# First AdaLN and norm phase: PSUM layout of the shift sums, and the split of the modulation between the Scalar and Vector engines

A Trainium2 kernel in raw Bass, reviewed for correctness before it was run.

## The reference

~~~python
import jax, jax.numpy as jnp
from jax import lax
import numpy as np
D_MODEL = 1024
BATCH = 1
SEQ = 1024
DEPTH = 1
CHUNK = 64
HEAD_DIM = 64
NORM_EPS = 1e-6
SB_HEADS = 4
SB_BLOCK = 128
SWA_HEADS = 4
SWA_KV_HEADS = 2
SWA_GROUP = SWA_HEADS // SWA_KV_HEADS
SWA_WINDOW = 128
SWA_WINDOW_CHUNKS = SWA_WINDOW // CHUNK
GLA_HEADS = 4
GLA_DK = 64
GLA_DV = 128
GLA_GATE_RANK = 16
GLA_GATE_TAU = 16.0
SB_W = SB_HEADS * HEAD_DIM
SWA_QW = SWA_HEADS * HEAD_DIM
SWA_KVW = SWA_KV_HEADS * HEAD_DIM
GLA_KW = GLA_HEADS * GLA_DK
GLA_VW = GLA_HEADS * GLA_DV
MIX_W = SB_W + SWA_QW + GLA_VW
IN_SPLITS = (SB_W, SB_W, SB_W, SWA_QW, SWA_KVW, SWA_KVW, GLA_KW, GLA_KW, GLA_VW, GLA_VW, GLA_GATE_RANK)
IN_W = sum(IN_SPLITS)
PEER_HEADS = 8
PEER_KEYS = 128
PEER_EXPERTS = PEER_KEYS * PEER_KEYS
PEER_DQ = 256
PEER_TOPK = 16
PEER_TOKEN_BLOCK = 128
kernel_name = "hybrid_sb_swa_gla_peer_trunk"
F32 = jnp.float32
def rms_norm(x, gain):
    xf = x.astype(F32)
    y = xf * lax.rsqrt(jnp.mean(xf * xf, axis=-1, keepdims=True) + NORM_EPS)
    return (y * gain.astype(F32)).astype(x.dtype)
def alibi_slopes(n):
    return jnp.asarray(2.0 ** (-8.0 * np.arange(1, n + 1) / n), dtype=F32)
def stick_breaking_attention(q, k, v):
    B, S, H, d = q.shape
    scale = d ** -0.5
    outs = []
    for i in range(S // SB_BLOCK):
        q0, q1 = i * SB_BLOCK, (i + 1) * SB_BLOCK
        z = jnp.einsum('bthd,bshd->bhts', q[:, q0:q1], k[:, :q1], preferred_element_type=F32) * scale
        t_pos = q0 + jnp.arange(SB_BLOCK)[:, None]
        s_pos = jnp.arange(q1)[None, :]
        mask = s_pos < t_pos
        log_keep = jnp.where(mask, jax.nn.log_sigmoid(-z), 0.0)
        log_surv = lax.cumsum(log_keep, axis=3, reverse=True) - log_keep
        w = jnp.where(mask, jnp.exp(jax.nn.log_sigmoid(z) + log_surv), 0.0)
        outs.append(jnp.einsum('bhts,bshd->bthd', w.astype(v.dtype), v[:, :q1]))
    return jnp.concatenate(outs, axis=1)
def swa_sink_attention(q, k, v, g_q, g_k, sinks):
    B, S, _, d = q.shape
    nC = S // CHUNK
    L = SWA_WINDOW_CHUNKS * CHUNK
    q = rms_norm(q, g_q)
    k = rms_norm(k, g_k)
    qc = q.reshape(B, nC, CHUNK, SWA_KV_HEADS, SWA_GROUP, d)
    def band(x):
        xc = x.reshape(B, nC, CHUNK, SWA_KV_HEADS, d)
        parts = [jnp.pad(xc, ((0, 0), (o, 0), (0, 0), (0, 0), (0, 0)))[:, :nC]
                 for o in range(SWA_WINDOW_CHUNKS - 1, -1, -1)]
        return jnp.concatenate(parts, axis=2)
    kb, vb = band(k), band(v)
    logits = jnp.einsum('bnqhgd,bnkhd->bnhgqk', qc, kb, preferred_element_type=F32) * d ** -0.5
    qi = (SWA_WINDOW_CHUNKS - 1) * CHUNK + jnp.arange(CHUNK)
    kj = jnp.arange(L)
    dist = jnp.abs(qi[:, None] - kj[None, :]).astype(F32)
    slopes = alibi_slopes(SWA_HEADS).reshape(SWA_KV_HEADS, SWA_GROUP)
    bias = -slopes[:, :, None, None] * dist
    key_chunk = jnp.arange(nC)[:, None] - (SWA_WINDOW_CHUNKS - 1) + kj[None, :] // CHUNK
    valid = (key_chunk >= 0)[None, :, None, None, None, :]
    logits = jnp.where(valid, logits + bias, -jnp.inf)
    sink = jnp.broadcast_to(sinks.astype(F32).reshape(SWA_KV_HEADS, SWA_GROUP, 1, 1), logits.shape[:-1] + (1,))
    probs = jax.nn.softmax(jnp.concatenate([logits, sink], axis=-1), axis=-1)[..., :L]
    o = jnp.einsum('bnhgqk,bnkhd->bnqhgd', probs.astype(v.dtype), vb)
    return o.reshape(B, S, SWA_HEADS, d)
def gated_linear_attention(q, k, v, log_a):
    B, S, H, dk = q.shape
    dv = v.shape[-1]
    nC = S // CHUNK
    def chunks(x):
        return x.reshape(B, nC, CHUNK, H, x.shape[-1]).astype(F32)
    qc = chunks(q) * dk ** -0.5
    kc, vc = chunks(k), chunks(v)
    b = jnp.cumsum(chunks(log_a), axis=2)
    b_last = b[:, :, -1:]
    q_dec = qc * jnp.exp(b)
    k_inv = kc * jnp.exp(-b)
    k_end = kc * jnp.exp(b_last - b)
    causal = jnp.tril(jnp.ones((CHUNK, CHUNK), dtype=bool))
    a_intra = jnp.where(causal, jnp.einsum('bnthd,bnshd->bnhts', q_dec, k_inv), 0.0)
    o_intra = jnp.einsum('bnhts,bnshv->bnthv', a_intra, vc)
    chunk_decay = jnp.exp(b_last[:, :, 0])
    chunk_update = jnp.einsum('bnshd,bnshv->bnhdv', k_end, vc)
    def step(state, inp):
        decay, upd = inp
        return state * decay[..., None] + upd, state
    s0 = jnp.zeros((B, H, dk, dv), F32)
    _, s_prev = lax.scan(step, s0, (jnp.moveaxis(chunk_decay, 1, 0), jnp.moveaxis(chunk_update, 1, 0)))
    s_prev = jnp.moveaxis(s_prev, 0, 1)
    o_inter = jnp.einsum('bnthd,bnhdv->bnthv', q_dec, s_prev)
    return (o_intra + o_inter).reshape(B, S, H, dv).astype(v.dtype)
def hybrid_mixer(h, w_in, g_q, g_k, sinks, w_gla_a, b_gla_a, g_out, w_out):
    B, S, _ = h.shape
    proj = h @ w_in
    offsets = np.cumsum(IN_SPLITS)[:-1].tolist()
    (sb_q, sb_k, sb_v, swa_q, swa_k, swa_v,
     gla_q, gla_k, gla_v, gla_g, gla_lr) = jnp.split(proj, offsets, axis=-1)
    def heads(x, n):
        return x.reshape(B, S, n, -1)
    o_sb = stick_breaking_attention(heads(sb_q, SB_HEADS), heads(sb_k, SB_HEADS), heads(sb_v, SB_HEADS))
    o_swa = swa_sink_attention(heads(swa_q, SWA_HEADS), heads(swa_k, SWA_KV_HEADS),
                               heads(swa_v, SWA_KV_HEADS), g_q, g_k, sinks)
    log_a = jax.nn.log_sigmoid((gla_lr @ w_gla_a + b_gla_a).astype(F32)) / GLA_GATE_TAU
    o_gla = gated_linear_attention(heads(gla_q, GLA_HEADS), heads(gla_k, GLA_HEADS),
                                   heads(gla_v, GLA_HEADS), heads(log_a, GLA_HEADS))
    g_sb, g_swa, g_gla = jnp.split(g_out, [SB_W, SB_W + SWA_QW])
    o_sb = rms_norm(o_sb, g_sb.reshape(SB_HEADS, HEAD_DIM)).reshape(B, S, SB_W)
    o_swa = rms_norm(o_swa, g_swa.reshape(SWA_HEADS, HEAD_DIM)).reshape(B, S, SWA_QW)
    o_gla = rms_norm(o_gla, g_gla.reshape(GLA_HEADS, GLA_DV)).reshape(B, S, GLA_VW) * jax.nn.silu(gla_g)
    return jnp.concatenate([o_sb, o_swa, o_gla], axis=-1) @ w_out
def peer_block(hb, w_q, keys, u, v):
    T = hb.shape[0]
    K = PEER_TOPK
    q = (hb @ w_q).reshape(T, PEER_HEADS, 2, PEER_DQ // 2)
    s = jnp.einsum('thpd,pkd->thpk', q, keys, preferred_element_type=F32)
    top_s, top_i = lax.top_k(s, K)
    cand_s = (top_s[:, :, 0, :, None] + top_s[:, :, 1, None, :]).reshape(T, PEER_HEADS, K * K)
    cand_i = (top_i[:, :, 0, :, None] * PEER_KEYS + top_i[:, :, 1, None, :]).reshape(T, PEER_HEADS, K * K)
    best_s, pos = lax.top_k(cand_s, K)
    idx = jnp.take_along_axis(cand_i, pos, axis=-1)
    g = jax.nn.softmax(best_s, axis=-1)
    act = jax.nn.gelu(jnp.einsum('thkd,td->thk', u[idx], hb, preferred_element_type=F32), approximate=False)
    return jnp.einsum('thk,thkd->td', (g * act).astype(v.dtype), v[idx])
def peer_ffn(h, w_q, keys, u, v):
    B, S, D = h.shape
    hf = h.reshape(-1, PEER_TOKEN_BLOCK, D)
    y = lax.map(lambda hb: peer_block(hb, w_q, keys, u, v), hf)
    return y.reshape(B, S, D)
def setup_inputs(seed: int = 0) -> dict:
    key = jax.random.key(seed)
    ks = jax.random.split(key, 20)
    n = jax.random.normal
    L, D = DEPTH, D_MODEL
    return {
        "x": n(ks[0], (BATCH, SEQ, D), F32),
        "c": n(ks[1], (BATCH, D), F32),
        "w_ada": n(ks[2], (L, D, 6 * D), F32) * (0.3 * D ** -0.5),
        "b_ada": n(ks[3], (L, 6 * D), F32) * 0.01,
        "g_norm_mix": 1.0 + 0.02 * n(ks[4], (L, D), F32),
        "w_in": n(ks[5], (L, D, IN_W), F32) * D ** -0.5,
        "g_q": 1.0 + 0.02 * n(ks[6], (L, HEAD_DIM), F32),
        "g_k": 1.0 + 0.02 * n(ks[7], (L, HEAD_DIM), F32),
        "sinks": 0.5 * n(ks[8], (L, SWA_HEADS), F32),
        "w_gla_a": n(ks[9], (L, GLA_GATE_RANK, GLA_KW), F32) * GLA_GATE_RANK ** -0.5,
        "b_gla_a": 0.01 * n(ks[10], (L, GLA_KW), F32),
        "g_mix_out": 1.0 + 0.02 * n(ks[11], (L, MIX_W), F32),
        "w_out": n(ks[12], (L, MIX_W, D), F32) * MIX_W ** -0.5,
        "g_norm_ffn": 1.0 + 0.02 * n(ks[13], (L, D), F32),
        "w_peer_q": n(ks[14], (L, D, PEER_HEADS * PEER_DQ), F32) * D ** -0.5,
        "peer_keys": n(ks[15], (L, 2, PEER_KEYS, PEER_DQ // 2), F32) * (PEER_DQ // 2) ** -0.5,
        "peer_u": n(ks[16], (L, PEER_EXPERTS, D), F32) * D ** -0.5,
        "peer_v": n(ks[17], (L, PEER_EXPERTS, D), F32),
    }
def reference(x, c, w_ada, b_ada, g_norm_mix, w_in, g_q, g_k, sinks, w_gla_a, b_gla_a,
              g_mix_out, w_out, g_norm_ffn, w_peer_q, peer_keys, peer_u, peer_v):
    c_act = jax.nn.silu(c)
    for l in range(DEPTH):
        mod = (c_act @ w_ada[l] + b_ada[l])[:, None, :]
        shift1, scale1, gate1, shift2, scale2, gate2 = jnp.split(mod, 6, axis=-1)
        h = rms_norm(x, g_norm_mix[l]) * (1.0 + scale1) + shift1
        x = x + gate1 * hybrid_mixer(h, w_in[l], g_q[l], g_k[l], sinks[l], w_gla_a[l], b_gla_a[l],
                                     g_mix_out[l], w_out[l])
        h = rms_norm(x, g_norm_ffn[l]) * (1.0 + scale2) + shift2
        x = x + gate2 * peer_ffn(h, w_peer_q[l], peer_keys[l], peer_u[l], peer_v[l])
    return x
_drawn_inputs = setup_inputs
def setup_inputs(seed=0):
    import zlib
    import numpy as np
    out = dict(_drawn_inputs(seed))
    spreads = {}
    factors = {'b_ada': 3.414,
     'g_norm_mix': 6.988,
     'g_q': 8.0,
     'g_k': 8.0,
     'sinks': 8.0,
     'w_gla_a': 3.623,
     'b_gla_a': 64.0,
     'g_mix_out': 21.594,
     'g_norm_ffn': 26.198}
    for name, (base, spread) in spreads.items():
        noise = np.random.default_rng([zlib.crc32(name.encode()), seed]).standard_normal(out[name].shape)
        drawn = base * np.exp(spread * noise) if base else spread * noise
        out[name] = __import__('jax').numpy.asarray(drawn.astype(out[name].dtype))
    for name, factor in factors.items():
        out[name] = (out[name] * factor).astype(out[name].dtype)
    return out
~~~

## The kernel before

This version failed with a data race:

~~~text
PsumBankConflict: PSUM bank conflict (core 0): PE WRITE(mod_sums) and the earlier DVE READ(mod_sums) both use PSUM bank 6, partitions 0-31, and nothing orders them: the earlier instruction is DVE instruction #24 and engine PE is only synchronized with DVE instructions through #19. Two engines may not access one 2048-byte PSUM bank within the same 32-partition quadrant at the same time, reads included and whether or not their bytes overlap (here partitions 0-127 on DVE and 0-127 on PE): the bank is one single-ported RAM per partition and the hardware does not arbitrate. On trn2 the NEFF runs to completion and NRT reports TRAINIUM_NC_ERROR_TYPE_PSUM_COLLISION (NRT_EXEC_COMPLETED_WITH_ERR, code 1004), a colliding read can return corrupted data and a colliding Activation or DVE write is mostly dropped; measured for every pairing of a PE write, an Activation read or write and a DVE read or write in one block, clean across quadrants and across banks. Order the two with a semaphore wait, or put them on different banks. (neuron-cc's scheduler fences such pairs, in a pass concourse does not run; Tile serializes the accesses to each PSUM bank.)
Prior Instruction I-359 : DVE TensorTensor wait:S[mod_sums_ready]>=1 out=[dt.float32@shift_set:[[16, 128], [1, 4]]] in=[dt.float32@b_col_set:[[48, 128], [1, 4]], dt.float32@mod_sums_set:[[8, 128], [1, 4]]] op=AluOpType.subtract  update:S[ada_shift_ready]++1
[cut]
~~~

Parts that the change does not touch are left out, as marked.

~~~python
from contextlib import ExitStack
import numpy as np
import concourse.bass as bass
from concourse import mybir
F32 = mybir.dt.float32
F32R = mybir.dt.float32r
U32 = mybir.dt.uint32
ALU = mybir.AluOpType
ACT = mybir.ActivationFunctionType
AX = mybir.AxisListType
LINE = 512
P = 128
T = 1024
NT = T // P
D = 1024
KD = D // P
HALF = 512
EPS = 1e-6
HD = 64
H = 4
DV = 128
CHUNK = 64
NC = T // CHUNK
RANK = 16
TAU = 16.0
PH = 8
KEYS = 128
TOPK = 16
NEG = -1.0e30
SOFT_LINEAR = 30.0
NFM = 8
TMW = 256
NTM = 7
TM_SBV, TM_SWQ, TM_SWK, TM_SWV, TM_GV, TM_GG = 0, 256, 512, 640, 768, 1280
QKG = 6
SWA_ORDER = (0, 2, 1, 3)
NA = 4
NB_TILES = NT - NA
TA = NA * P
TBD = NB_TILES * P
PICKS = P * NA
class Steps:
    def __init__(self, eng, sem):
        self.eng, self.sem, self.n = eng, sem, 0
    def link(self, ins):
        self.n += 1
        ins.then_inc(self.sem, 1)
        self.eng.wait_ge(self.sem, self.n)
TAKEN = []
def recycle(nc):
    nc.clear_and_free_semaphores(list(TAKEN))
    TAKEN.clear()
    nc.all_engine_barrier()
EXP_AND_LN = 6
def load_exp_and_ln(nc):
    nc.scalar.add_instruction(mybir.InstLoadActFuncSet(
        name=nc.get_next_instruction_name(), engine=mybir.EngineType.Activation, ins=[], outs=[],
        act_func_set_id=EXP_AND_LN))
def allocators(nc, ctx):
    def sb(name, shape, dt=F32):
        return ctx.enter_context(nc.sbuf_tensor(name, shape, dt, align_bytes=LINE if dt is F32R else 32))
    def ps(name, shape, dt=F32):
        return ctx.enter_context(nc.psum_tensor(name, shape, dt))
    def sem(name):
        TAKEN.append(nc.alloc_semaphore(name))
        return TAKEN[-1]
    return sb, ps, sem
ON_SCALAR = 2
class Norm:
    def __init__(self, nc, ctx, k, src, which, hi, lo, tag):
        sb, ps, sem = allocators(nc, ctx)
        self.nc, self.k, self.src, self.which, self.hi, self.lo = nc, k, src, which, hi, lo
        self.x = sb(tag + "x", [P, NT, D])
        self.square = sb(tag + "square", [P, D])
        self.ssq = sb(tag + "ssq", [P, NT])
        self.std = sb(tag + "std", [P, NT])
        self.rstd = sb(tag + "rstd", [P, NT])
        self.eps = sb(tag + "eps", [P, 1])
        self.full = sb(tag + "full", [P, 2, KD, P])
        self.turned = ps(tag + "turned", [P, 2, KD, P])
        self.x_in = [sem(tag + f"x_in{n}") for n in range(NT)]
        (self.ssq_ready, self.std_ready, self.rstd_ready, self.normed, self.turned_ready, self.full_ready,
         self.hi_ready, self.lo_ready, self.eps_ready, self.part_ready) = map(
            sem, [tag + n for n in ("ssq_ready", "std_ready", "rstd_ready", "normed", "turned_ready", "full_ready",
                                    "hi_ready", "lo_ready", "eps_ready", "part_ready")])
    def columns(self, parts, n):
        per = NT // len(parts)
        return parts[n // per][:, :, n % per * P:(n % per + 1) * P]
    def load(self, sp, n):
        sp.dma_start(self.x[:, n], self.src[n * P:(n + 1) * P, :]).then_inc(self.x_in[n], 16)
    def deviation(self, act, n):
        act.wait_ge(self.x_in[n], 16)
        if n == 0:
            act.wait_ge(self.eps_ready, 1)
        self.nc.scalar.activation(self.square[:], self.x[:, n], ACT.Square,
                                  accum_out=self.ssq[:, n:n + 1]).then_inc(self.ssq_ready, 1)
        act.wait_ge(self.ssq_ready, n + 1)
        self.nc.scalar.activation(self.std[:, n:n + 1], self.ssq[:, n:n + 1], ACT.Sqrt, bias=self.eps[:, 0:1],
                                  scale=1.0 / D).then_inc(self.std_ready, 1)
    def split_high(self, act, n):
        act.wait_ge(self.full_ready, n + 1)
        self.nc.scalar.activation(self.columns(self.hi, n), self.full[:, n % 2], ACT.Copy).then_inc(self.hi_ready, 1)
    def prepare(self, dve):
        self.nc.vector.memset(self.eps[:], EPS).then_inc(self.eps_ready, 1)
    def normalise(self, dve, n):
        dve.wait_ge(self.std_ready, n + 1)
        dve.wait_ge(self.x_in[n], 16)
        self.nc.vector.reciprocal(self.rstd[:, n:n + 1], self.std[:, n:n + 1]).then_inc(self.rstd_ready, 1)
        dve.wait_ge(self.rstd_ready, n + 1)
        self.nc.vector.tensor_scalar(self.x[:, n], self.x[:, n], self.rstd[:, n:n + 1], None,
                                     ALU.mult).then_inc(self.normed, 1)
    def modulate(self, dve, n):
        dve.wait_ge(self.turned_ready, n + 1)
        if n >= 2:
            dve.wait_ge(self.lo_ready, n - 1)
        for j in range(ON_SCALAR, KD):
            last = self.nc.vector.tensor_scalar(self.full[:, n % 2, j], self.turned[:, n % 2, j],
                                                self.k.scale[:, self.which, j:j + 1],
                                                self.k.shift[:, self.which, j:j + 1], ALU.mult, ALU.add)
        last.then_inc(self.full_ready, 1)
    def modulate_rest(self, act, n):
        act.wait_ge(self.turned_ready, n + 1)
        if n >= 2:
            act.wait_ge(self.lo_ready, n - 1)
        for j in range(ON_SCALAR):
            last = self.nc.scalar.activation(self.full[:, n % 2, j], self.turned[:, n % 2, j], ACT.Identity,
                                             bias=self.k.shift[:, self.which, j:j + 1],
                                             scale=self.k.scale[:, self.which, j:j + 1])
        last.then_inc(self.part_ready, 1)
        act.wait_ge(self.part_ready, n + 1)
    def split_low(self, eng, n):
        eng.wait_ge(self.hi_ready, n + 1)
        eng.tensor_tensor(self.columns(self.lo, n), self.full[:, n % 2],
                                     self.columns(self.hi, n).bitcast(F32), ALU.subtract).then_inc(self.lo_ready, 1)
    def turn(self, pe, n):
        pe.wait_ge(self.normed, n + 1)
        if n >= 2:
            pe.wait_ge(self.full_ready, n - 1)
            pe.wait_ge(self.part_ready, n - 1)
        for j in range(KD):
            mm = self.nc.tensor.transpose(self.turned[:, n % 2, j], self.x[:, n, j * P:(j + 1) * P],
                                          self.k.ident[:])
        mm.then_inc(self.turned_ready, 1)
def adaln_and_norm(nc, k, d, constants, hi, lo):
    with ExitStack() as ctx:
        sb, ps, sem = allocators(nc, ctx)
        norm = Norm(nc, ctx, k, d["x"], 0, (hi,), (lo,), "n1_")
        HJ = KD // 2
        AHEAD = 3
        c_raw = sb("c_raw", [P, KD])
        c_sig = sb("c_sig", [P, KD])
        c_act = k.c_act
        c_rep = sb("c_rep", [P, KD, P])
        b_col, g_col = k.b_col, k.g_col
        w = sb("w_ada_half", [P, 4, KD, HALF])
        part = sb("ada_part", [P, 2, HALF])
        masked = sb("ada_masked", [P, HJ, P])
        column = sb("ada_column", [P, HJ])
        row = ps("mod_row", [P, 2, HALF])
        sums = ps("mod_sums", [P, 2, HJ])
        w_in = [[sem(f"ada_w_in{i}_{q}") for q in range(2)] for i in range(4)]
        const_in, c_in, small_in, gate_in, c_sig_ready, c_ready, row_ready, row_taken, part_ready, sums_ready, vec, \
            shift_ready, scale_ready = map(sem, (
                "const_in", "ada_c_in", "ada_small_in", "ada_gate_in", "c_sig_ready", "c_ready", "mod_row_ready",
                "mod_row_taken", "ada_part_ready", "mod_sums_ready", "ada_vec", "ada_shift_ready", "ada_scale_ready"))
        with nc.Block(no_gpsimd_drain=True) as block:
            @block.sync
            def _(sp):
                def load_half(i, m, h):
                    for q in range(2):
                        ks = slice(q * HJ, (q + 1) * HJ)
                        src = d["w_ada"][:, m * D + h * HALF:m * D + (h + 1) * HALF].rearrange("(k p) n -> p k n", p=P)
                        sp.dma_start(w[:, i, ks], src[:, ks]).then_inc(w_in[i][q], 16)
                sp.dma_start(c_raw[:], d["c_col"]).then_inc(c_in, 16)
                load_half(0, 0, 0)
                for dst, name in constants:
                    sp.dma_start(dst[:], d[name]).then_inc(const_in, 16)
                for dst, name in ((b_col, "b_ada_col"), (g_col, "g_norm_col")):
                    sp.dma_start(dst[:], d[name]).then_inc(small_in, 16)
                load_half(2, 1, 0)
                load_half(1, 0, 1)
                load_half(3, 1, 1)
                for n in range(NT):
                    norm.load(sp, n)
                for which, dst in enumerate((k.gate1, k.gate2)):
                    sp.dma_start(dst[:], d["b_gate_rep"][:, which]).then_inc(gate_in, 16)
            @block.scalar
            def _(act):
                act.wait_ge(c_in, 16)
                nc.scalar.activation(c_sig[:], c_raw[:], ACT.Sigmoid).then_inc(c_sig_ready, 1)
                for n in range(AHEAD):
                    norm.deviation(act, n)
                act.wait_ge(shift_ready, 2)
                act.wait_ge(scale_ready, 2)
                for n in range(NT):
                    norm.modulate_rest(act, n)
                    norm.split_high(act, n)
                    if n + AHEAD < NT:
                        norm.deviation(act, n + AHEAD)
            @block.gpsimd
            def _(pool):
                for n in range(NT - 1):
                    norm.split_low(pool, n)
                pool.wait_ge(norm.lo_ready, NT - 1)
            @block.tensor
            def _(pe):
                def scale_row(h):
                    for kk in range(KD):
                        if kk % HJ == 0:
                            pe.wait_ge(w_in[2 + h][kk // HJ], 16)
                        mm = nc.tensor.matmul(row[:, h], c_rep[:, kk], w[:, 2 + h, kk],
                                              start=kk == 0, stop=kk == KD - 1)
                    mm.then_inc(row_ready, 1)
                def shift_sums(h):
                    pe.wait_ge(part_ready, h + 1)
                    for j in range(HJ):
                        mm = nc.tensor.matmul(sums[:, h, j:j + 1], part[:, h, j * P:(j + 1) * P], k.neg_ones[:, 0:1],
                                              start=True, stop=True)
                    mm.then_inc(sums_ready, 1)
                pe.wait_ge(c_ready, 1)
                scale_row(0)
                pe.wait_ge(const_in, 16 * len(constants))
                shift_sums(0)
                scale_row(1)
                shift_sums(1)
                for n in range(NT):
                    norm.turn(pe, n)
            @block.vector
            def _(dve):
                s = Steps(dve, vec)
                norm.prepare(dve)
                dve.wait_ge(c_in, 16)
                dve.wait_ge(c_sig_ready, 1)
                s.link(nc.vector.tensor_tensor(c_act[:], c_raw[:], c_sig[:], ALU.mult))
                nc.vector.tensor_copy(c_rep[:], c_act[:].unsqueeze(2).to_broadcast([P, KD, P])).then_inc(c_ready, 1)
                def accumulate(h):
                    for kk in range(KD):
                        if kk % HJ == 0:
                            dve.wait_ge(w_in[h][kk // HJ], 16)
                        c = c_act[:, kk:kk + 1]
                        if kk == 0:
                            s.link(nc.vector.tensor_scalar(part[:, h], w[:, h, kk], c, None, ALU.mult))
                            continue
                        last = nc.vector.scalar_tensor_tensor(part[:, h], w[:, h, kk], c, part[:, h], ALU.mult, ALU.add)
                        if kk < KD - 1:
                            s.link(last)
                    last.then_inc(part_ready, 1)
                def take_shift(h):
                    js = slice(h * HJ, (h + 1) * HJ)
                    dve.wait_ge(sums_ready, h + 1)
                    nc.vector.tensor_tensor(k.shift[:, 0, js], b_col[:, 0, js], sums[:, h], ALU.subtract).then_inc(shift_ready, 1)
                def take_scale(h):
                    js = slice(h * HJ, (h + 1) * HJ)
                    dve.wait_ge(row_ready, h + 1)
                    nc.vector.tensor_tensor(masked[:], row[:, h].rearrange("p (j c) -> p j c", j=HJ),
                                            k.ident[:].unsqueeze(1).to_broadcast([P, HJ, P]),
                                            ALU.mult).then_inc(row_taken, 1)
                    dve.wait_ge(row_taken, h + 1)
                    s.link(nc.vector.tensor_reduce(column[:], masked[:], AX.X, ALU.add))
                    s.link(nc.vector.tensor_tensor(column[:], column[:], b_col[:, 1, js], ALU.add))
                    nc.vector.scalar_tensor_tensor(k.scale[:, 0, js], column[:], 1.0, g_col[:, 0, js],
                                                   ALU.add, ALU.mult).then_inc(scale_ready, 1)
                accumulate(0)
                dve.wait_ge(small_in, 32)
                dve.wait_ge(const_in, 16 * len(constants))
                accumulate(1)
                take_scale(0)
                take_shift(0)
                for n in range(AHEAD):
                    norm.normalise(dve, n)
                take_shift(1)
                take_scale(1)
                dve.wait_ge(shift_ready, 2)
                dve.wait_ge(scale_ready, 2)
                for n in range(NT):
                    norm.modulate(dve, n)
                    if n + AHEAD < NT:
                        norm.normalise(dve, n + AHEAD)
                norm.split_low(dve, NT - 1)
                dve.wait_ge(gate_in, 32)
def project_in(nc, k, d, hi, lo, fm, tm, wide_row):
    with ExitStack() as ctx:
        sb, ps, sem = allocators(nc, ctx)
        raw = sb("w_in_raw", [P, 2, KD * TMW])
        whi = sb("w_in_hi", [P, 2, KD * TMW], F32R)
        wlo = sb("w_in_lo", [P, KD * TMW], F32R)
        out = ps("w_in_out", [P, 2, 2048])
        HJ = KD // 2
        BUFS = 4
        late = [(m, h) for m in (2, 5, 4, 3) for h in range(2)]
        LAST = len(late) * KD
        ada = [raw[:, b // 2, KD * P + b % 2 * HALF:KD * P + (b % 2 + 1) * HALF] for b in range(BUFS)]
        part = [wide_row[:, b * HALF:(b + 1) * HALF] for b in range(2)]
        decay = wide_row[:, 0:2 * NC].rearrange("p (g n) -> p g n", g=2)
        def spare(at):
            return tm[:, :, at:at + P]
        pre, soft, cum = ([spare(at), spare(at + P)] for at in (TM_GV, TM_GV + 2 * P, TM_GG))
        fresh, lr = spare(TM_GG + 2 * P)[:, 0], spare(TM_GG + 3 * P)[0:RANK]
        wa, ba = tm[0:RANK, 0, TM_SBV:TM_SBV + 2 * P], tm[:, 1, TM_SBV:TM_SBV + 2]
        ADD_AT, LOG_AT, SCAN_AT, EXP_AT, SCALE_AT = 3, 5, 9, 10, 11
        assert SCALE_AT <= NFM + 1 + TM_GV // TMW
        def tiles(a):
            return a.rearrange("p (t c) -> p t c", c=P)
        column = k.late_column
        ada_in = [sem(f"late_w_in{b}") for b in range(BUFS)]
        ada_used, row_ready, row_taken, vec, act_vec = map(sem, (
            "late_w_used", "late_row_ready", "late_row_taken", "late_vec", "gl_act_vec"))
        w_arrived = [sem("w_in_arrived0"), sem("w_in_arrived1")]
        hi_ready, lo_ready, done, evacuated, gate_in, pre_ready, pre_taken, capped, soft_ready, cum_ready, e_ready, \
            q_scaled, k_scaled = map(
                sem, ("w_in_hi_ready", "w_in_lo_ready", "w_in_done", "w_in_evacuated", "gl_gate_in", "gl_pre_ready",
                      "gl_pre_taken", "gl_capped", "gl_soft_ready", "gl_cum_ready", "gl_e_ready", "gl_q_scaled",
                      "gl_k_scaled"))
        jobs = [("lr", 0, RANK)] + [("fm", j, P) for j in range(NFM)] + [("tm", j, TMW) for j in range(NTM)]
        def source(kind, j):
            if kind == "lr":
                return d["w_in_lr"]
            return d["w_in_fm" if kind == "fm" else "w_in_tm"][j]
        def evacuate(eng, n, who):
            kind, j, wide = jobs[n]
            if (kind == "tm") != bool(who):
                return
            eng.wait_ge(done, n + 1)
            if kind == "fm":
                nc.scalar.activation(fm[:, j], out[:, n % 2, 0:T], ACT.Copy).then_inc(evacuated, 1)
            elif kind == "lr":
                nc.scalar.activation(lr, tiles(out[0:RANK, n % 2, 0:T]), ACT.Copy).then_inc(evacuated, 1)
            else:
                if j == 0:
                    eng.wait_ge(evacuated, n)
                nc.vector.tensor_copy(tm[:, :, j * TMW:(j + 1) * TMW],
                                      out[:, n % 2].rearrange("p (t c) -> p t c", t=NT)).then_inc(evacuated, 1)
        with nc.Block(no_gpsimd_drain=True) as block:
            @block.sync
            def _(sp):
                def load_late(i):
                    m, h = late[i]
                    for kk in range(KD):
                        n = KD * i + kk
                        if n >= BUFS:
                            sp.wait_ge(ada_used, n - BUFS + 1)
                        src = d["w_ada"][kk * P:(kk + 1) * P, m * D + h * HALF:m * D + (h + 1) * HALF]
                        sp.dma_start(ada[n % BUFS], src).then_inc(ada_in[n % BUFS], 16)
                for n, (kind, j, wide) in enumerate(jobs):
                    if n >= 2:
                        sp.wait_ge(lo_ready, n - 1)
                    if kind == "tm":
                        sp.wait_ge(ada_used, LAST)
                    sp.dma_start(raw[:, n % 2, 0:KD * wide], source(kind, j)).then_inc(w_arrived[n % 2], 16)
                    if n == 1:
                        for dst, name in ((wa, "w_gla_a"), (ba, "b_gla_col"), (fresh, "chunk_fresh")):
                            src = d[name][:, 0:P] if dst is fresh else d[name]
                            sp.dma_start(dst, src).then_inc(gate_in, 16)
                    if 1 <= n <= len(late):
                        load_late(n - 1)
            @block.scalar
            def _(act):
                def logs(g):
                    act.wait_ge(capped, g + 1)
                    s.link(nc.scalar.activation(soft[g], soft[g], ACT.Exp))
                    nc.scalar.activation(soft[g], soft[g], ACT.Ln, bias=1.0).then_inc(soft_ready, 1)
                def exponentials(g):
                    act.wait_ge(cum_ready, g + 1)
                    nc.scalar.activation(soft[g], cum[g], ACT.Exp, scale=1.0 / TAU).then_inc(e_ready, 1)
                    nc.scalar.activation(pre[g], cum[g], ACT.Exp, scale=-1.0 / TAU).then_inc(e_ready, 1)
                    ends = cum[g].rearrange("p t (n c) -> p t n c", c=CHUNK)[:, :, :, CHUNK - 1]
                    nc.scalar.activation(decay[:, g].rearrange("p (t n) -> p t n", t=NT), ends, ACT.Exp,
                                         scale=1.0 / TAU).then_inc(e_ready, 1)
                s = Steps(act, act_vec)
                load_exp_and_ln(nc)
                for n, (kind, j, wide) in enumerate(jobs):
                    act.wait_ge(w_arrived[n % 2], 16 * (n // 2 + 1))
                    if n >= 2:
                        act.wait_ge(done, n - 1)
                    nc.scalar.activation(whi[:, n % 2, 0:KD * wide], raw[:, n % 2, 0:KD * wide],
                                         ACT.Copy).then_inc(hi_ready, 1)
                    if n >= 1:
                        evacuate(act, n - 1, 0)
                    for g in range(2):
                        if n == LOG_AT:
                            logs(g)
                        if n == EXP_AT:
                            if g == 0:
                                act.wait_ge(row_ready, len(late))
                            exponentials(g)
                evacuate(act, len(jobs) - 1, 0)
            @block.vector
            def _(dve):
                s = Steps(dve, vec)
                def accumulate(i):
                    if i >= 2:
                        dve.wait_ge(row_ready, i - 1)
                    for kk in range(KD):
                        n = KD * i + kk
                        dve.wait_ge(ada_in[n % BUFS], 16 * (n // BUFS + 1))
                        c = k.c_act[:, kk:kk + 1]
                        if kk == 0:
                            last = nc.vector.tensor_scalar(part[i % 2], ada[n % BUFS], c, None, ALU.mult)
# ... lines 399 to 403 left out
                def take(i):
                    m, h = late[i]
                    which, js, at = m // 3, slice(h * HJ, (h + 1) * HJ), slice(h * HALF, (h + 1) * HALF)
                    row = out[:, (i + 1) % 2, 3 * HALF:4 * HALF]
                    dve.wait_ge(row_ready, i + 1)
                    if m in (2, 5):
                        gate = (k.gate1, k.gate2)[which][:, at]
                        nc.vector.tensor_tensor(gate, gate, row, ALU.subtract).then_inc(row_taken, 1)
                    elif m == 3:
                        nc.vector.tensor_tensor(k.shift[:, which, js], k.b_col[:, m, js], row[:, 0:HJ],
                                                ALU.subtract).then_inc(row_taken, 1)
                    else:
                        s.link(nc.vector.tensor_tensor(column[:], k.b_col[:, m, js], row[:, 0:HJ], ALU.subtract))
                        nc.vector.scalar_tensor_tensor(k.scale[:, which, js], column[:], 1.0, k.g_col[:, which, js],
                                                       ALU.add, ALU.mult).then_inc(row_taken, 1)
                def add_bias(g):
# ... lines 420 to 440 left out
                for n, (kind, j, wide) in enumerate(jobs):
# ... lines 442 to 444 left out
                    nc.vector.tensor_tensor(wlo[:, 0:KD * wide], raw[:, n % 2, 0:KD * wide],
                                            whi[:, n % 2, 0:KD * wide].bitcast(F32), ALU.subtract).then_inc(lo_ready, 1)
                    if n >= 1:
                        evacuate(dve, n - 1, 1)
# ... lines 449 to 464 left out
            def _(pe):
                def late_rows(i):
# ... lines 467 to 473 left out
                    else:
                        for j in range(HJ):
                            mm = nc.tensor.matmul(row[:, j:j + 1], part[i % 2][:, j * P:(j + 1) * P], k.neg_ones[:, 0:1],
                                                  start=True, stop=True)
# ... lines 478 to 520 left out
def stick_breaking(nc, k, d, fm, tm, o, w_out):
    units = [(h, j) for h in range(H) for j in range(NT - 1, -1, -1)]
    REST = slice(H * HD, D)
    SQRT_AT = NT + 1
    SCALE_AT = SQRT_AT + 3
    assert SCALE_AT + 2 * NT <= len(units)
    DEPTH = 3
# ... lines 528 to 738 left out
def sliding_window(nc, k, d, tm, o):
    W2 = 2 * P
    with ExitStack() as ctx:
# ... lines 742 to 766 left out
        with nc.Block(no_gpsimd_drain=True) as block:
# ... lines 768 to 799 left out
            def _(dve):
# ... lines 801 to 813 left out
                for m in range(NT):
# ... lines 815 to 823 left out
                    if m >= 2:
                        dve.wait_ge(es_ready, m - 1)
                    s.link(nc.vector.tensor_tensor(shifted[:, b], sinks[:], top[:, b], ALU.subtract))
                    n = W2 if m else P
                    nc.vector.tensor_tensor(logit[:, b, :, cols(m)], logit[:, b, :, cols(m)],
                                            top[:, b].unsqueeze(2).to_broadcast([P, H, n]),
                                            ALU.subtract).then_inc(logit_ready, 1)
                    if m >= 1:
                        finish(m - 1)
# ... lines 833 to 1027 left out
def split_in_place(nc, ctx, name, shape, side="left"):
    start = -(-nc.sbuf_base // LINE) * LINE
    raw = ctx.enter_context(nc.sbuf_tensor(name, shape, F32, side=side, align_bytes=LINE))
# ... lines 1031 to 1038 left out
def project_out_and_norm(nc, k, d, o, w_out, x1, his, los, load_ahead):
    with ExitStack() as ctx:
        sb, ps, sem = allocators(nc, ctx)
        SLOTS = 3
        PIECES = 4
        KQ = KD // PIECES
# ... lines 1045 to 1056 left out
        turned_ready, hi_ready, lo_ready, whi_ready, wlo_ready, y_ready, gated_ready, x1_ready, stored, \
            ssq_ready, std_ready, rstd_ready, normed, turned2_ready, full_ready, hi2_ready, lo2_ready, eps_ready \
            = map(sem, ("po_turned_ready", "po_hi_ready", "po_lo_ready", "po_whi_ready", "po_wlo_ready", "po_y_ready",
# ... lines 1060 to 1071 left out
        with nc.Block(no_gpsimd_drain=True) as block:
# ... lines 1073 to 1081 left out
            def _(pool):
# ... lines 1083 to 1085 left out
                def split_low(t):
                    pool.wait_ge(hi2_ready, t + 1)
                    nc.gpsimd.tensor_tensor(columns(los, t), blocks(t), columns(his, t).bitcast(F32),
                                            ALU.subtract).then_inc(lo2_ready, 1)
                for p in range(0, NT, 2):
                    store(p)
# ... lines 1092 to 1135 left out
            def _(dve):
                def split_w(s, q):
                    dve.wait_ge(whi_ready, PIECES * s + q + 1)
                    at = slice(q * KQ, (q + 1) * KQ)
                    nc.vector.tensor_tensor(wlo[s][:, at], raw[s][:, at], whi[:, s, at].bitcast(F32),
                                            ALU.subtract).then_inc(wlo_ready, 1)
                def split_low(t):
                    dve.wait_ge(hi_ready, t + 1)
                    if t >= 2:
                        dve.wait_ge(y_ready, ends[t - 2] + 1)
                    nc.vector.tensor_tensor(lo[:, t % 2], turned[:, t % 2], hi[:, t % 2].bitcast(F32),
                                            ALU.subtract).then_inc(lo_ready, 1)
                def residual(n):
                    s, t = units[n]
# ... lines 1150 to 1160 left out
                def modulate(t):
                    dve.wait_ge(turned2_ready, t + 1)
                    for j in range(KD):
                        last = nc.vector.tensor_scalar(blocks(t)[:, j], turned2[:, j], k.scale[:, 1, j:j + 1],
                                                       k.shift[:, 1, j:j + 1], ALU.mult, ALU.add)
                    last.then_inc(full_ready, 1)
                nc.vector.memset(eps[:], EPS).then_inc(eps_ready, 1)
# ... lines 1168 to 1223 left out
PER_HEAD = 6
PER_STEP = 18
STEPS = 4
AFTER_HEADS = 8
ROUTED = PH * PER_HEAD + AFTER_HEADS
assert ROUTED + STEPS * PER_STEP == KEYS
class Ahead:
# ... lines 1231 to 1263 left out
    def split_low(self, eng, n, c, first):
# ... lines 1265 to 1267 left out
        eng.tensor_tensor(self.ulo[:, c], self.u[:, c], self.uhi[:, c].bitcast(F32),
                          ALU.subtract).then_inc(self.ulo_ready, 1)
    def dots(self, pe, n, c, first):
        pe.wait_ge(self.uhi_ready, n + 1)
# ... lines 1272 to 1287 left out
class ExpertInputs:
    def __init__(self, nc, ctx, d):
        sem = allocators(nc, ctx)[2]
        def sb(name, shape, dt=F32):
            return ctx.enter_context(nc.sbuf_tensor(name, shape, dt, side="right", align_bytes=LINE if dt is F32R else 32))
# ... lines 1293 to 1320 left out
class RouteInputs:
    def __init__(self, nc, ctx, d):
# ... lines 1323 to 1325 left out
        self.w_in, self.const_in = nc.alloc_semaphore("ro_w_in"), nc.alloc_semaphore("ro_const_in")
# ... lines 1327 to 1330 left out
def route(nc, k, d, hi, lo, first_T, second_T, gate_T, sparse, acts, inputs, stream):
    ROWS = 3
    SHORT = 4
    WIDE = ROWS * TOPK
    CAND = WIDE + (TOPK - ROWS) * SHORT
    assert all((a + 1) * (b + 1) > TOPK for a in range(ROWS, TOPK) for b in range(SHORT, TOPK))
    LOWEST = -3.0e38
    with ExitStack() as ctx:
# ... lines 1339 to 1371 left out
        LINKS = 26
        with nc.Block(no_gpsimd_drain=True) as block:
# ... lines 1374 to 1391 left out
            def _(pool):
                def split(h, p):
                    pool.wait_ge(hi_ready, 2 * h + p + 1)
                    nc.gpsimd.tensor_tensor(wlo[:, p], raw[:, p], whi[:, p].bitcast(F32),
                                            ALU.subtract).then_inc(lo_ready, 1)
                def head(h, last):
                    for c in range(PER_HEAD):
# ... lines 1399 to 1518 left out
            def _(dve):
# ... lines 1520 to 1528 left out
                def head(h, first):
# ... lines 1530 to 1571 left out
                    nc.vector.tensor_tensor(shifted[:], best[:], best[:, :, 0:1].to_broadcast([P, NT, TOPK]),
                                            ALU.subtract).then_inc(shifted_ready, 1)
                    nc.vector.tensor_tensor(half[:, 0], half[:, 0], short_row[:], ALU.max)
                    link(nc.vector.tensor_tensor(half_at[:, 1], best_at[:], mask[:], ALU.bitwise_and))
# ... lines 1576 to 1600 left out
TB = 64
NB = TBD // TB
TG = 8
def gate_matrix(nc, d, hi, lo, first_T, second_T, gate_T, scratch, acts, stream):
    with ExitStack() as ctx:
# ... lines 1606 to 1615 left out
        GPB = TB // TG
        GPI = 2 * GPB
        assert STEPS == NB // 2
        COUNT = STEPS * PER_STEP
# ... lines 1620 to 1721 left out
RING = 8
def experts(nc, k, d, hi, lo, total, scratch, acts, sparse, x1, result, stream):
    CH = KEYS
    ST = CH // 2
    NY = 2 * NB_TILES
    HELD = NY // 4
    ADDED = NY - HELD
    PER = PICKS // ST
    assert PER == RING
    with ExitStack() as ctx:
# ... lines 1732 to 1767 left out
        with nc.Block(no_gpsimd_drain=True) as block:
# ... lines 1769 to 1910 left out
            def _(dve):
# ... lines 1912 to 1949 left out
                def stage(s, b, first, last):
# ... lines 1951 to 1953 left out
                    def rows(c, a, z):
                        if not opening:
                            for j in range(PER * c + a, PER * c + z):
                                add_row(s - 1, j, first)
                    def sums(n):
                        if not opening:
                            add(s - 1, n, first)
                    for c in range(2):
# ... lines 1962 to 1965 left out
                        if first:
                            weigh(s, c)
                            sums(3 * c)
                            low_u(n + 2, c)
                            low_weights(s, b, c)
                            sums(3 * c + 1)
                            sums(3 * c + 2)
                            rows(c, 0, 8)
                            continue
                        weigh(s, c)
                        sums(3 * c)
                        rows(c, 0, 1)
                        if not last or n + 2 < CH:
# ... lines 1979 to 1981 left out
                        rows(c, 2, 3)
                        sums(3 * c + 1)
                        rows(c, 3, 5)
                        sums(3 * c + 2)
                        rows(c, 5, 8)
                run(dve, stage)
# ... lines 1988 to 2012 left out
class Sparse:
    def __init__(self, nc, ctx):
        def sb(name, shape, dt=F32):
            return ctx.enter_context(nc.sbuf_tensor(name, shape, dt, side="right"))
# ... lines 2017 to 2020 left out
def trunk(nc, d, out):
    TAKEN.clear()
    x1 = nc.dram_tensor("x1_scratch", [T, D], F32)
    gates = nc.dram_tensor("gate_scratch", [NB, P, KEYS, TB], F32)
    acts = nc.dram_tensor("act_scratch", [KEYS, P, TA], F32)
    with ExitStack() as ctx:
        sb, ps, sem = allocators(nc, ctx)
        k = Kept()
        k.ident = sb("ident", [P, P])
        k.shift, k.scale = sb("shift", [P, 2, KD]), sb("scale", [P, 2, KD])
        k.gate2 = sb("gate2", [P, D])
        with ExitStack() as mix:
            def sbm(name, shape, dt=F32):
                return mix.enter_context(nc.sbuf_tensor(name, shape, dt, side="right"))
            k.gate1 = sbm("gate1", [P, D])
            k.c_act, k.b_col, k.g_col = sbm("c_act", [P, KD]), sbm("b_col", [P, 6, KD]), sbm("g_col", [P, 2, KD])
            k.late_column = sbm("late_column", [P, KD // 2])
            names = ("ident", "neg_tri", "neg_ones", "sb_far", "sb_near")
            with ExitStack() as parts:
# ... lines 2040 to 2042 left out
                with ExitStack() as normed:
                    hi, lo = (normed.enter_context(nc.sbuf_tensor(n, [P, KD, T], F32R, side="right", align_bytes=LINE))
# ... lines 2045 to 2067 left out
        first_T, second_T, gate_T = (picked.enter_context(nc.sbuf_tensor(n, [P, TBD], F32, side="right"))
# ... lines 2069 to 2122 left out
def kernel(**inputs):
# ... lines 2124 to 2127 left out
    for name, a in _layout(inputs).items():
        arrays[name + "_dram"] = a = np.ascontiguousarray(a)
        d[name] = nc.dram_tensor(name + "_dram", a.shape, mybir.dt.from_np(a.dtype), kind="ExternalInput").ap()
    out = nc.dram_tensor("out_dram", (T, D), F32, kind="ExternalOutput").ap()
# ... lines 2132 to 2135 left out
~~~

## The change

The change removes PSUM bank sharing between engines in the first phase. The two halves of the shift sums get a bank each, so the matmuls of the second half cannot meet the Vector engine's read of the first. The modulation is now divided on a bank boundary: on even tiles the Scalar engine takes blocks 0 to 3 and the Vector engine blocks 4 to 7, and on odd tiles the Vector engine takes all eight. The Scalar engine keeps its average of two blocks per tile, and the `part_ready` counts are rescaled to one increment per even tile.

~~~diff
--- before.py
+++ after.py
@@ -64,9 +64,9 @@
     def sem(name):
         TAKEN.append(nc.alloc_semaphore(name))
         return TAKEN[-1]
     return sb, ps, sem
-ON_SCALAR = 2
+ON_SCALAR = KD // 2
 class Norm:
     def __init__(self, nc, ctx, k, src, which, hi, lo, tag):
         sb, ps, sem = allocators(nc, ctx)
         self.nc, self.k, self.src, self.which, self.hi, self.lo = nc, k, src, which, hi, lo
@@ -112,9 +112,9 @@
     def modulate(self, dve, n):
         dve.wait_ge(self.turned_ready, n + 1)
         if n >= 2:
             dve.wait_ge(self.lo_ready, n - 1)
-        for j in range(ON_SCALAR, KD):
+        for j in range(0 if n % 2 else ON_SCALAR, KD):
             last = self.nc.vector.tensor_scalar(self.full[:, n % 2, j], self.turned[:, n % 2, j],
                                                 self.k.scale[:, self.which, j:j + 1],
                                                 self.k.shift[:, self.which, j:j + 1], ALU.mult, ALU.add)
         last.then_inc(self.full_ready, 1)
@@ -126,18 +126,18 @@
             last = self.nc.scalar.activation(self.full[:, n % 2, j], self.turned[:, n % 2, j], ACT.Identity,
                                              bias=self.k.shift[:, self.which, j:j + 1],
                                              scale=self.k.scale[:, self.which, j:j + 1])
         last.then_inc(self.part_ready, 1)
-        act.wait_ge(self.part_ready, n + 1)
+        act.wait_ge(self.part_ready, n // 2 + 1)
     def split_low(self, eng, n):
         eng.wait_ge(self.hi_ready, n + 1)
         eng.tensor_tensor(self.columns(self.lo, n), self.full[:, n % 2],
                                      self.columns(self.hi, n).bitcast(F32), ALU.subtract).then_inc(self.lo_ready, 1)
     def turn(self, pe, n):
         pe.wait_ge(self.normed, n + 1)
         if n >= 2:
             pe.wait_ge(self.full_ready, n - 1)
-            pe.wait_ge(self.part_ready, n - 1)
+            pe.wait_ge(self.part_ready, n // 2)
         for j in range(KD):
             mm = self.nc.tensor.transpose(self.turned[:, n % 2, j], self.x[:, n, j * P:(j + 1) * P],
                                           self.k.ident[:])
         mm.then_inc(self.turned_ready, 1)
@@ -156,9 +156,9 @@
         part = sb("ada_part", [P, 2, HALF])
         masked = sb("ada_masked", [P, HJ, P])
         column = sb("ada_column", [P, HJ])
         row = ps("mod_row", [P, 2, HALF])
-        sums = ps("mod_sums", [P, 2, HJ])
+        sums = ps("mod_sums", [P, 2, HALF])
         w_in = [[sem(f"ada_w_in{i}_{q}") for q in range(2)] for i in range(4)]
         const_in, c_in, small_in, gate_in, c_sig_ready, c_ready, row_ready, row_taken, part_ready, sums_ready, vec, \
             shift_ready, scale_ready = map(sem, (
                 "const_in", "ada_c_in", "ada_small_in", "ada_gate_in", "c_sig_ready", "c_ready", "mod_row_ready",
@@ -192,9 +192,10 @@
                     norm.deviation(act, n)
                 act.wait_ge(shift_ready, 2)
                 act.wait_ge(scale_ready, 2)
                 for n in range(NT):
-                    norm.modulate_rest(act, n)
+                    if n % 2 == 0:
+                        norm.modulate_rest(act, n)
                     norm.split_high(act, n)
                     if n + AHEAD < NT:
                         norm.deviation(act, n + AHEAD)
             @block.gpsimd
@@ -247,9 +248,9 @@
                     last.then_inc(part_ready, 1)
                 def take_shift(h):
                     js = slice(h * HJ, (h + 1) * HJ)
                     dve.wait_ge(sums_ready, h + 1)
-                    nc.vector.tensor_tensor(k.shift[:, 0, js], b_col[:, 0, js], sums[:, h], ALU.subtract).then_inc(shift_ready, 1)
+                    nc.vector.tensor_tensor(k.shift[:, 0, js], b_col[:, 0, js], sums[:, h, 0:HJ], ALU.subtract).then_inc(shift_ready, 1)
                 def take_scale(h):
                     js = slice(h * HJ, (h + 1) * HJ)
                     dve.wait_ge(row_ready, h + 1)
                     nc.vector.tensor_tensor(masked[:], row[:, h].rearrange("p (j c) -> p j c", j=HJ),
~~~

## The check

The check is the build for the chip, then a run in the instruction-level simulator with its race detector on. The run must end, and the outputs must be finite and agree with the reference within bounds. The ways it can end:

A. it passes
B. a data race: two accesses to the same memory (SBUF, PSUM or DRAM) that nothing orders, a PSUM bank conflict among them
C. a semaphore race: a wait that different increments can meet, or an increment or clear that is not ordered with a wait and can change what the wait sees
D. deadlock or hang: instructions wait on each other for ever, whether the build finds the cycle, the simulator stops, or the run times out
E. NaN or inf turns up in an output or on the way
F. wrong values: finite, but they differ from the reference by more than the check allows
G. a read of memory that was never written or still holds another tile's data, or an access out of bounds
H. the build refuses the kernel: no space, an operand or instruction that the hardware rules do not allow, or a check of the builder such as low-precision accumulation
I. the chip stops the program with an error

## The review, before the run

**PSUM space and `sums`.** `turned` is 2·8·128·4 = 8192 bytes, which is banks 0–3. `row` takes banks 4–5. The old report placed `mod_sums` in bank 6, which confirms this base. `sums` at `[P, 2, HALF]` is 4096 bytes, so it takes banks 6 and 7 and exactly fills the eight.
- `shift_sums(1)` now writes bank 7 while `take_shift(0)` reads bank 6, so the reported pair is gone.
- `row[:, 0]` and `row[:, 1]` already had a bank each.
- The read is narrowed to `sums[:, h, 0:HJ]`, four columns that are all written.
- Each column is a single `start=True, stop=True` matmul. Clearing the written bits leaves the neighbouring columns' data, as the Trainium skill's PSUM page says.

**`turned` banks.** Four blocks of 128 fp32 fill one 2 KiB bank.
- Even tiles: the Scalar engine reads bank 0 and the Vector engine reads bank 1.
- Odd tiles: the Vector engine alone reads banks 2 and 3.
- So the Scalar and Vector engines never share a bank. At the old value of 2 they would have collided in bank 0 or 2.

**PE reuse of a `turned` slot.** `turn(n)` waits `full_ready >= n-1` and `part_ready >= n // 2`.
- For n = 2, 4, 6 it needs 1, 2, 3 part increments, which are exactly tiles 0; 0, 2; 0, 2, 4.
- For n = 3, 5, 7 it needs 1, 2, 3. This is harmless, because slot 1 has no Scalar reader.
- The Scalar engine's own wait, `n // 2 + 1`, gives 1, 2, 3, 4 for its four calls.

**`full`.** On even tiles `split_high` follows the Scalar engine's own `part_ready` wait and `full_ready >= n+1`. On odd tiles the Vector engine writes all eight blocks before `full_ready`. Reuse is held by `lo_ready >= n-1`, which also implies that `split_high(n-2)` finished. No block is left unwritten.

**Deadlock.** The Scalar engine skips `modulate_rest` on odd tiles, and nobody waits for a part increment from them. `normalise(n+3)` needs `deviation(n+3)`, which follows `split_high(n)`, which needs `modulate(n)`; the Vector engine issues that earlier. No cycle.

**Shift and scale.** Both engines wait `shift_ready >= 2` and `scale_ready >= 2` before modulating. The sign is right: `b_col` minus the product with `neg_ones`. The arithmetic of each block is unchanged.

**Least trusted place: `lo_ready`.** Pool increments it for tiles 0 to 6 and the Vector engine for tile 7, through `norm.split_low(dve, NT - 1)`. Pool ends with `pool.wait_ge(norm.lo_ready, NT - 1)`, a wait for 7.
- The Vector engine's increment follows `hi_ready >= 8`, which follows `modulate(7)`, which waits only for `lo_ready >= 6`.
- Nothing orders it after Pool's seventh increment. By order alone, six Pool increments plus the Vector engine's one can meet the wait while Pool's tile 6 is still being written.
- The block has `no_gpsimd_drain=True`, so this wait is what covers Pool's last write.
- Timing favours Pool. After tile 5 is done, its tile 6 needs about 2–3 µs. The Vector engine needs eight blocks (about 2 µs), then a 1024-wide Scalar copy (about 1 µs), then its own subtract (about 1.1 µs).
- A detector that asks which increments could meet a wait may still report it. The lines are unchanged, and the old version stopped before reaching them, so that failure clears nothing.
- `evacuate` in `project_in` does order its two producers, with `eng.wait_ge(evacuated, n)`. No such line stands here.

**Later phases.** Most of their code is not shown, and the old run never reached it. The visible late-row bank, `out[..., 3 * HALF:4 * HALF]`, is clear of the `0:T` evacuation. A bank shared in hidden code remains possible.

The edited lines hold under every count. What remains is the unchanged `lo_ready` tail and the unseen phases; timing and the narrow scope of the edit lean towards a pass, though not firmly.

A 0.46, B 0.15, C 0.26, D 0.03, E 0.01, F 0.04, G 0.02, H 0.02, I 0.01

Forecast: A

## The result

The version failed with a semaphore race.

~~~text
SemaphoreRace: DVE (I-464) increments semaphore 115:n1_lo_ready from 7 to 8 and is not ordered after Pool (I-468)'s wait for it >= 7, which can be met by Pool (I-175) (incremented it to 7) and also by this update: on hardware the wait may pass after either.
~~~

## The repair

A later version passed the same check. Against the failing version:

~~~diff
--- before.py
+++ after.py
@@ -124,20 +124,20 @@
             act.wait_ge(self.lo_ready, n - 1)
         for j in range(ON_SCALAR):
             last = self.nc.scalar.activation(self.full[:, n % 2, j], self.turned[:, n % 2, j], ACT.Identity,
                                              bias=self.k.shift[:, self.which, j:j + 1],
                                              scale=self.k.scale[:, self.which, j:j + 1])
         last.then_inc(self.part_ready, 1)
         act.wait_ge(self.part_ready, n // 2 + 1)
     def split_low(self, eng, n):
         eng.wait_ge(self.hi_ready, n + 1)
-        eng.tensor_tensor(self.columns(self.lo, n), self.full[:, n % 2],
-                                     self.columns(self.hi, n).bitcast(F32), ALU.subtract).then_inc(self.lo_ready, 1)
+        return eng.tensor_tensor(self.columns(self.lo, n), self.full[:, n % 2],
+                                     self.columns(self.hi, n).bitcast(F32), ALU.subtract)
     def turn(self, pe, n):
         pe.wait_ge(self.normed, n + 1)
         if n >= 2:
             pe.wait_ge(self.full_ready, n - 1)
             pe.wait_ge(self.part_ready, n // 2)
         for j in range(KD):
             mm = self.nc.tensor.transpose(self.turned[:, n % 2, j], self.x[:, n, j * P:(j + 1) * P],
                                           self.k.ident[:])
         mm.then_inc(self.turned_ready, 1)
@@ -195,19 +195,19 @@
                 for n in range(NT):
                     if n % 2 == 0:
                         norm.modulate_rest(act, n)
                     norm.split_high(act, n)
                     if n + AHEAD < NT:
                         norm.deviation(act, n + AHEAD)
             @block.gpsimd
             def _(pool):
                 for n in range(NT - 1):
-                    norm.split_low(pool, n)
+                    norm.split_low(pool, n).then_inc(norm.lo_ready, 1)
                 pool.wait_ge(norm.lo_ready, NT - 1)
             @block.tensor
             def _(pe):
                 def scale_row(h):
                     for kk in range(KD):
                         if kk % HJ == 0:
                             pe.wait_ge(w_in[2 + h][kk // HJ], 16)
                         mm = nc.tensor.matmul(row[:, h], c_rep[:, kk], w[:, 2 + h, kk],
                                               start=kk == 0, stop=kk == KD - 1)
~~~

## Which parts matter

Each of these was run through the same check:

- only the part of the repair at lines 133 to 134 (from `eng.tensor_tensor(self.columns(self.lo, n), self.full[:, n % 2],`) of the failing version: deadlocked ("DeadlockException: Deadlock detected! / simulate(): machine quiescent with 18 timeline(s) still parked — deadlock: /   core 0 I-117: parked on SemWait { wait: SyncWait { sync_type: semaphore, id: 115, ant_name: Some("n1_lo_ready"), wait_mode: sem_ge_imm, wait_value: Some(1), wait_reg: None }, receive_overhead_ns: 8 }")

## Why

**The fault.** `lo_ready` has two producers. `split_low` ends in `ALU.subtract).then_inc(self.lo_ready, 1)` for whichever engine calls it. Pool calls it in `for n in range(NT - 1):`, seven times for tiles 0 to 6. The Vector engine calls it once, in `norm.split_low(dve, NT - 1)`, for tile 7. Pool then closes with `pool.wait_ge(norm.lo_ready, NT - 1)`, a wait for 7.

That wait is meant to say that Pool's seven subtracts are done. It counts increments without regard to who made them, so six from Pool and one from the Vector engine also make 7.

**Why nothing forbids that order.**
- The largest wait on `lo_ready` on the Vector engine is in `modulate(7)`, for n - 1 = 6. It shows that tiles 0 to 5 are done and says nothing of Pool's tile 6.
- The Vector engine's `split_low` for tile 7 then waits `hi_ready` for 8. That needs `split_high(7)`, which needs `full_ready` at 8, which `modulate(7)` gives. None of these steps waits for Pool's tile 6.
- Pool may start tile 6 once `hi_ready` is 7, and may still be in it when the Vector engine increments.

**The message.** In the simulated run Pool got there first, and the Vector engine's update went "from 7 to 8". I-464 is the only Vector increment of this semaphore, the one for tile 7. I-468 is the only wait for 7, Pool's closing one. I-175 is Pool's seventh increment, for tile 6. The race is reported because I-464 is not ordered after I-468, so either increment could satisfy the wait.

**The change under review did not create it.** The `split_low` method, both calls and the closing wait are the same in the version before, whose run reported the PSUM conflict first. The `sums` layout, `ON_SCALAR`, the even and odd split and the rescaled `part_ready` counts play no part. The later version keeps them where the diff shows them, and passes.

**The repair.** It has two halves.
- `split_low` now returns the instruction without an increment, so `norm.split_low(dve, NT - 1)`, itself unedited, no longer touches `lo_ready`.
- Pool's loop adds `.then_inc(norm.lo_ready, 1)`, so Pool is the only producer and 7 can only mean Pool's seven.

The first half alone was run and deadlocked. In code order, `modulate_rest` on the Scalar engine and `modulate` on the Vector engine first wait on `lo_ready` at n = 2, for n - 1 = 1. The holder is Pool's `split_low` for tile 0, which in that variant signals nothing, so the count stays 0. The printed timeline is parked on exactly that wait for 1; the message does not name its engine. The Pool half alone was not run. `split_low` would return None there, so the chained call could not work.

This cures the ambiguity rather than hiding it. No ordering is lost with the eighth increment, since the waits shown on `lo_ready` reach at most 7.

**Not settled.** After the repair no semaphore shown in this block reports the end of the Vector engine's tile 7 subtract. In the failing version none waited for it either. The later version passes, so something at or after the block's end satisfies the check, but the printed code does not show what. Whether the earlier version would have raised this race with only its reported `mod_sums` conflict fixed was not run.

## On a chip

It could do harm: if the Vector engine's increment lands before Pool finishes tile 6, Pool's closing wait passes early, and in a block opened with `no_gpsimd_drain=True` the next phase could read stale `lo` columns. The early pass rests on the code; the stale read is inferred from the flag's name and was not run. The review's estimated timing favours Pool finishing first, but no run shown measured it on a chip.

## The review in hindsight

The review named the cause exactly and chose another letter. It named both producers, quoted the closing wait, counted that "six Pool increments plus the Vector engine's one can meet the wait", showed that `modulate(7)` waits only for 6, and contrasted `evacuate`, which does order its two producers. It gave C 0.26.

The step that went wrong is the weighing: "timing and the narrow scope of the edit lean towards a pass". The stated check includes a race detector, and the earlier report was already phrased as "nothing orders them", which is a claim about order and not about speed. An estimate that Pool is likely to finish first cannot close a suspicion of that kind. The review had established that no line orders the two, so C should have led.

The narrow scope of the edit was no comfort either. The review itself noted that the old run stopped before these lines, so no run shown had cleared them.

Its account of the edited lines agrees with the runs: neither a PSUM conflict nor a `part_ready` fault was reported, and the later version passes with those edits in place.

## What to carry to other kernels

When two engines increment one semaphore, take each wait on it and ask whether a different mix of increments can reach the value; if so, the wait does not show that the intended work is done. This kernel was repaired by leaving the semaphore one producer. Do not close such a question with timing, because the race detector judges order. When a fix removes the first reported failure, read again the unchanged code that the stopped run never cleared. When an increment moves out of a shared helper, move every needed one to the callers: removing it without adding Pool's back deadlocked.
